# A change to a kernel

A Trainium2 kernel in raw Bass. Each change is traced through the code before it is run; then its result is given, and at the end why.

## The inputs

From the reference program:

~~~python
D_MODEL = 1024
BATCH = 1
SEQ = 256
DEPTH = 1
HEAD_DIM = 64
FOX_HEADS = 4
MLA_HEADS = 6
DIL_HEADS = 6
MLA_Q_RANK = 384
MLA_KV_RANK = 256
MLA_NOPE_DIM = 64
MLA_ROPE_DIM = 32
MLA_QK_DIM = MLA_NOPE_DIM + MLA_ROPE_DIM
MLA_V_DIM = 64
ROT_DIM = HEAD_DIM // 4
ROPE_THETA = 500000.0
DILATED_PATTERNS = ((128, 1), (512, 4), (2048, 16))
Q_BLOCK = 128
FOX_WIDTH = FOX_HEADS * HEAD_DIM
MLA_WIDTH = MLA_HEADS * MLA_V_DIM
DIL_WIDTH = DIL_HEADS * HEAD_DIM
MIX_WIDTH = FOX_WIDTH + MLA_WIDTH + DIL_WIDTH
MEM_TOKENS = 256
MEM_HEADS = 4
MEM_WIDTH = MEM_HEADS * HEAD_DIM
N_EXPERTS = 32
TOP_K = 4
D_EXPERT = 1024
SWIGLU_ALPHA = 1.702
SWIGLU_LIMIT = 7.0
MOE_CHUNK = 512
RMS_EPS = 1e-6
IN_SPLIT_SIZES = (FOX_WIDTH, FOX_WIDTH, FOX_WIDTH, FOX_HEADS,
                  MLA_Q_RANK, MLA_KV_RANK, MLA_ROPE_DIM,
                  DIL_WIDTH, DIL_WIDTH, DIL_WIDTH)
IN_SPLIT_POINTS = tuple(int(v) for v in np.cumsum(IN_SPLIT_SIZES)[:-1])
~~~

The reference program's inputs, by name, type and shape:

~~~text
x: float32 [1, 256, 1024]
mem: float32 [1, 256, 1024]
positions: int32 [1, 256]
g_mix: float32 [1, 1024]
w_in: float32 [1, 1024, 2596]
b_forget: float32 [1, 4]
g_qa: float32 [1, 64]
g_ka: float32 [1, 64]
g_cq: float32 [1, 384]
g_ckv: float32 [1, 256]
w_uq: float32 [1, 384, 576]
w_ukv: float32 [1, 256, 768]
g_qb: float32 [1, 96]
g_kb: float32 [1, 96]
g_qc: float32 [1, 64]
g_kc: float32 [1, 64]
g_group: float32 [1, 1024]
w_out: float32 [1, 1024, 1024]
g_xmem: float32 [1, 1024]
g_mem: float32 [1, 1024]
w_mq: float32 [1, 1024, 256]
w_mkv: float32 [1, 1024, 512]
g_qm: float32 [1, 64]
g_km: float32 [1, 64]
w_mo: float32 [1, 256, 1024]
g_ffn: float32 [1, 1024]
w_router: float32 [1, 1024, 32]
b_router: float32 [1, 32]
w_e1: float32 [1, 32, 1024, 2048]
b_e1: float32 [1, 32, 2048]
w_e2: float32 [1, 32, 1024, 1024]
b_e2: float32 [1, 32, 1024]
~~~

## The kernel

This version passes the check below. Parts that the changes do not touch are left out, as marked.

~~~python
import itertools
import math
import numpy as np
import concourse.bass as bass
from concourse import mybir
F32 = mybir.dt.float32
I32 = mybir.dt.int32
ALU = mybir.AluOpType
ACT = mybir.ActivationFunctionType
AX = mybir.AxisListType
P = 128
D = 1024
T = 256
NT = T // P
KC = D // P
# ... lines 16 to 24 left out
E = 32
F = 1024
SLOTS = 64
MAX_ROUNDS = T // SLOTS
# ... lines 29 to 42 left out
U_OF = {n: u for u, n in enumerate(UNIT_NAMES)}
W1_ROWS, W2_ROWS = 4, 8
W1_UNITS, W2_UNITS = KC // W1_ROWS, F // P // W2_ROWS
W1_HALVES, W2_HALVES = 2 * W1_UNITS, 2 * W2_UNITS
UNIT = 2 * F * W1_ROWS
# ... lines 48 to 53 left out
B_W1, B_W2, B_SCAT, B_GATHER, B_HID = 0, 2, 3, 5, 6
def build(nc, x, mem, positions, g_mix, w_in, b_forget, g_qa, g_ka, g_cq, g_ckv, w_uq, w_ukv,
          g_qb, g_kb, g_qc, g_kc, g_group, w_out, g_xmem, g_mem, w_mq, w_mkv, g_qm, g_km,
          w_mo, g_ffn, w_router, b_router, w_e1, b_e1, w_e2, b_e2, out):
    base = 16512
    def at(name, shape, off, dt=F32):
        return nc.alloc_sbuf_tensor_at(name, shape, dt, offset=base + off)
    ring = [at(f"ring{k}", [P, UNIT], 32768 * a) for k, a in enumerate((0, 1, 3, 4, 2))]
    win = {n: at(f"w_in_{n}", [P, KC, b - a], o) for n, (a, b, o) in CHUNKS.items()}
    cqT = at("cq_T", [P, 3, T], 61568)
    ckvT = at("ckv_T", [P, 2, T], 96256)
    wmkv = at("w_mkv_sb", [P, KC, 512], 0)
    wout = at("w_out_sb", [P, KC, D], 16384)
    mlaT = at("mla_T", [P, 2, MLA_H, T], 65536)
    dilT = at("dil_T", [P, 2, 3, T], 77824)
    Vb = at("mla_v", [P, NT, MLA_H, HD], 83968)
    QKb = at("mla_qk", [P, 2, NT, MLA_H, QK], 87040)
    sq = at("squares", [P, 2304], 87040)
    proj = at("proj", [P, NT, IN_W], 98304)
    smalls = at("small_gains", [P, 1096], 119104)
    NBs = at("mask_bias", [P, 2, 384], 123488)
    g_rows = at("gain_rows", [3 * KC, P], 126560)
    gmix_row = at("gain_mix_rows", [KC, P], 127136)
    gmix = at("gain_mix", [P, KC], 127072)
    PT2 = at("probs_T_2", [P, 2, 384], 93184)
    foxT = at("fox_T", [P, 2, 2, T], 126560)
    wukv = at("w_ukv_sb", [P, 2, MLA_H * 128], 131072)
    memx = at("mem_sb", [P, NT, D], 131072)
# ... lines 82 to 88 stand in the diff
    KVm = at("mem_kv", [P, NT, 512], 151552)
    memT = at("mem_kT", [P, 2, T], 155648)
    forget = at("forget_sums", [P, 2, T], 157696)
    SQ = at("head_squares", [P, 2, 3, T], 157696)
    qsq = at("mem_q_squares", [P, 2, T], 157696)
    qmT = at("mem_qT", [P, 2, T], 159744)
    omT = at("mem_oT", [P, 2, T], 161792)
    junk_x2 = at("squares_row", [P, D], 157696)
    Z = 163840
    X = at("x_sb", [P, NT, D], Z)
    H = at("h_sb", [P, NT, D], Z + 8192)
    OT = at("heads_T", [P, KC, T], Z + 8192)
    b1T = at("b1_T", [P, E, 16], Z + 16384)
    hot = at("hot_slot", [P, NT, SLOTS], Z + 18432)
    hotg = at("hot_gate", [P, NT, P], Z + 18944)
    hotT = at("hot_gate_T", [P, T], Z + 19968)
    spread = at("ident_folded", [P, E], Z + 18944)
    spread8 = at("ident_columns", [P, 2], Z + 19072)
    x2_slope = at("root_slope", [P, 1], Z + 19104)
    rank_iota = at("rank_iota", [P, SLOTS], Z + 19200)
# ... lines 109 to 115 left out
    ident = at("ident", [P, P], Z + 23744)
# ... lines 117 to 126 left out
                  ("b_forget", b_forget)]
    small_at = 0
    for n_, a_ in small_list:
        w_ = a_.shape[-1]
        SG[n_] = late_smalls[:, small_at:small_at + w_] if small_at < 160 else smalls[:, small_at - 160:small_at - 160 + w_]
        small_at += w_
    O = Z + 29824
    hT = at("h_T", [P, KC, T], O)
    SCR = at("scratch", [P, 2560], O + 8192)
    Sb, Pb, PTb = (SCR[:, 768 * k:768 * k + 768].rearrange("p (b n) -> p b n", b=2) for k in range(3))
    Pm = at("mem_probs", [P, NT, 4 * T], O + 8192)
    junk_x1 = Pm[:, 1, :]
    rt = at("route", [P, 8, NT, 36], O + 8192)
    gate_twice = at("gate_twice", [P, NT, 3 * E], O + 10496)
    Hs = at("hidden", [P, F], O)
    xgT = at("xg_T", [P, KC // 2, 2, SLOTS], O + 4096)
    xg = at("xg_rows", [P, D // 2], O + 6144)
    glu = at("glu", [P, KC // 2, 2, SLOTS], O + 8192)
# ... lines 145 to 150 stand in the diff
    PS = nc.alloc_psum_tensor("banks", [P, 8, 512], F32)
    sems = {}
    def S(name):
        if name not in sems:
            sems[name] = nc.alloc_semaphore(name)
        return sems[name]
    V, G, A, TE = nc.vector, nc.gpsimd, nc.scalar, nc.tensor
    REQ = {"x": 2, "latents": 4, "fox": 16, "mla": 24, "mem": 2, "dil": 24, "mem_k": 8,
           "x1_0": 1, "x1_1": 1, "x2_0": 1, "x2_1": 1}
    NREQ = sum(REQ.values())
    REQ_AT = dict(zip(REQ, itertools.accumulate(REQ.values(), initial=0)))
    REQ_NO = {n: k for k, n in enumerate(REQ)}
    def cols_of(kind, name):
        a = kind * NREQ + REQ_AT[name]
        return stat[:, a:a + REQ[name]]
    o = 4 * NREQ
    rowmax, rowsum, rowinv = stat[:, o:o + 4], stat[:, o + 4:o + 12], stat[:, o + 12:o + 16]
# ... lines 168 to 208 left out
    def row_cols(q):
        a = P * W1_ROWS * (q // W1_ROWS) + q % W1_ROWS
        return slice(a, a + W1_ROWS * (P - 1) + 1, W1_ROWS)
    def hidden_cols(q, par):
        return slice(2 * q + par, 2 * q + par + W2_ROWS * (P - 1) + 1, W2_ROWS)
    class Banks:
        def __init__(self, first):
            self.first, self.n = first, 0
        def next(self):
            self.n += 1
            return PS[:, self.first + (self.n - 1) % 4, :]
    made, turned_no, left_no = {}, {}, {}
    def bank_of(name):
        return PS[:, 4 + (made[name] - 1) % 4, :]
# ... lines 223 to 227 left out
    def _(pe):
        product, turn = Banks(4), Banks(0)
        held = [None] * 4
        def into(name, release=None):
            bank = product.next()
            made[name] = product.n
# ... lines 234 to 241 left out
        def turn_blocks(name, blocks, rows=P):
            bank = turn.next()
            turned_no[name] = turn.n
            if turn.n > 4:
                pe.wait_ge(S("turned_out"), turn.n - 4)
            for k, src in enumerate(blocks):
                ins = TE.transpose(bank[0:rows, P * k:P * k + P], src, ident[:])
            ins.then_inc(S("turned"), 1)
        def keep_busy(n):
            pe.wait_ge(S("turned_out"), turn.n - 3)
            for _ in range(n):
                TE.matmul(PS[:, turn.n % 4, 0:P], ident[:], ident[:], start=True, stop=True)
# ... lines 254 to 256 left out
        def multiply(name, lhs, rhs, n):
            bank = into(name)
            for c in range(n):
                l, r = lhs(c), rhs(c)
                ins = TE.matmul(bank[:, 0:r.shape[-1]], l, r, start=(c == 0), stop=(c == n - 1))
# ... lines 262 to 268 left out
        def scores(*names):
            banks = [into("score_" + name) for name in names]
            for a, b, q0, n in ((0, 128, 0, P), (128, 384, P, 2 * P)):
                for name, bank in zip(names, banks):
                    q, k = ATT[U_OF[name]][0:2]
                    ins = TE.matmul(bank[:, a:b], q[:, q0:q0 + P], k[:, 0:n],
# ... lines 275 to 277 left out
            if names[0][0] == "f":
                pe.wait_ge(S("mm_out"), left_no["cum"])
                for a, b, q0, n in ((0, 128, 0, P), (128, 384, P, 2 * P)):
                    for name, bank in zip(names, banks):
                        r = slice(E * U_OF[name], E * U_OF[name] + E)
                        ins = TE.matmul(bank[:, a:b], forget[r, 0, q0:q0 + P], forget[r, 1, 0:n], start=False, stop=a > 0)
# ... lines 284 to 289 left out
        def values(p):
            pe.wait_ge(S("turned_out"), turned_no["p_" + PAIRS[p][1]])
            bank = into(f"values{p}", [("v_left", 2 * p + 2)])
            for a, c, at_, (first_, last_) in ((0, 0, 0, (True, True)), (P, 0, P, (True, False)), (2 * P, 1, P, (False, True))):
                for par, name in enumerate(PAIRS[p]):
                    u = U_OF[name]
                    ins = TE.matmul(bank[64 * par:64 * par + 64, at_:at_ + P], ATT[u][2][c], probs_T(u)[:, a:a + P],
                                    start=first_, stop=last_)
            ins.then_inc(S("mm_done"), 1)
        def group_sums(g):
# ... lines 300 to 302 left out
            for t in range(NT):
                ins = TE.matmul(bank[:, t:t + 1], SQ[:, s, 0, t * P:(t + 1) * P], U[:, 2, 0:1], start=True, stop=True)
# ... lines 305 to 313 left out
        for _ in range(4):
            TE.matmul(PS[:, 3, 0:P], ident[:], ident[:], start=True, stop=True)
        pe.wait_ge(S("g_mix_in"), 16)
        bank = turn.next()
        turned_no["gmix"] = turn.n
        TE.transpose(bank[:, 0:KC], gmix_row[:], ident[0:KC, 0:KC]).then_inc(S("turned"), 1)
        pe.wait_ge(S("x0_in"), 16)
        turn_rows("x", X, 0)
        def latent_q(t, part):
            if part == 0:
                into(f"cq{t}")
            for c in range(4 * part, 4 * part + 4):
                ins = TE.matmul(bank_of(f"cq{t}")[:, 0:Q_RANK], rows(t)(c), win["cq"][:, c, :], start=(c == 0),
# ... lines 327 to 329 left out
        pe.wait_ge(S("turned_out"), turned_no["x01"])
# ... lines 331 to 336 left out
        pe.wait_ge(S("turned_out"), turned_no["x11"])
# ... lines 338 to 341 left out
        bank = turn.next()
        turned_no["gains"] = turn.n
        pe.wait_ge(S("turned_out"), turn.n - 4)
        TE.transpose(bank[:, 0:3 * KC], g_rows[:], ident[0:3 * KC, 0:3 * KC]).then_inc(S("turned"), 1)
# ... lines 346 to 355 left out
        pe.wait_ge(S("turned_out"), turned_no["ckv"])
# ... lines 357 to 371 left out
        def forget_sums():
# ... lines 373 to 375 left out
            TE.matmul(bank[:, 0:P], logs[0], U[:, 0, :], start=True, stop=True)
            TE.matmul(bank[:, P:2 * P], logs[0], U[:, 2, :], start=True, stop=False)
            TE.matmul(bank[:, P:2 * P], logs[1], U[:, 0, :], start=False, stop=True).then_inc(S("mm_done"), 1)
        into("cum")
        pe.wait_ge(S("w_in_qc_in"), 16)
        bank = into("qc0")
        for c in range(KC):
            if c == KC - 1:
                forget_sums()
            ins = TE.matmul(bank[:, 0:384], rows(0)(c), win["qc"][:, c, :], start=(c == 0), stop=(c == KC - 1))
        ins.then_inc(S("mm_done"), 1)
        pe.wait_ge(S("turned_out"), turned_no["fox1"])
# ... lines 388 to 403 left out
        pe.wait_ge(S("turned_out"), turned_no["mla12"])
# ... lines 405 to 420 left out
        pe.wait_ge(S("turned_out"), turned_no["mem01"])
# ... lines 422 to 424 left out
        pe.wait_ge(S("turned_out"), turned_no["mem11"])
# ... lines 426 to 435 left out
        pe.wait_ge(S("turned_out"), turned_no["dil1b"])
# ... lines 437 to 467 left out
        def queries(t):
            bank = into(f"q{t}", [("q_left", t + 1)])
            for j in range(2):
                for c in range(KC):
                    if j == 0 and c % 4 == 0:
                        pe.wait_ge(S("turned_out"), turned_no[f"x1_{t}{c // 4}"])
                    ins = TE.matmul(bank[:, P * j:P * j + P], wmq[:, c, P * j:P * j + P], hT[:, c, t * P:(t + 1) * P],
                                    start=(c == 0), stop=(c == KC - 1))
            ins.then_inc(S("mm_done"), 1)
        def query_sums(t):
            pe.wait_ge(S("q_squared"), t + 1)
            bank = into(f"ss{t}")
            for j in range(2):
                ins = TE.matmul(bank[:, j:4:2], qsq[:, j, t * P:(t + 1) * P], halves, start=True, stop=True)
            ins.then_inc(S("mm_done"), 1)
        def mem_scores(t):
            pe.wait_ge(S("q_left"), t + 1)
            banks = [into(f"s{par}{t}", [("mem_exped", 4 * t + 2 * par + 2)]) for par in range(2)]
            for j in range(2):
                for par in range(2):
                    r = 64 * par
                    ins = TE.matmul(banks[par][:, T * j:T * j + T], qmT[r:r + 64, j, t * P:(t + 1) * P],
# ... lines 490 to 496 left out
        def mem_values(t):
            pe.wait_ge(S("turned_out"), turned_no[f"pm{t}1"])
            bank = into(f"o{t}", [("o_left", t + 1)])
            for j in range(2):
                for c in range(2):
                    for par in range(2):
                        a = 256 + 64 * (2 * j + par)
                        b = 512 * par + 256 * j + P * c
                        ins = TE.matmul(bank[64 * par:64 * par + 64, P * j:P * j + P], KVm[:, c, a:a + 64],
                                        H[:, t, b:b + P], start=(c == 0), stop=(c == 1))
# ... lines 507 to 511 left out
        def route(t):
            bank = turn.next()
            turned_no[f"parts{t}"] = turn.n
            pe.wait_ge(S("turned_out"), turn.n - 4)
            for half in range(2):
                pe.wait_ge(S("turned_out"), turned_no[f"x2_{t}{half}"])
                for k in range(4):
                    c = 4 * half + k
                    ins = TE.matmul(bank[E * k:E * k + E, 0:P], router_w[:, c, :], hT[:, c, t * P:(t + 1) * P],
                                    start=(half == 0), stop=(half == 1))
            ins.then_inc(S("turned"), 1)
        def logits(t):
            bank = into(f"router{t}")
            pe.wait_ge(S("turned_out"), turned_no[f"parts{t}"])
            TE.matmul(bank[:, 0:E], parts[:, t, :], spread[:], start=True, stop=True).then_inc(S("mm_done"), 1)
        merge("d", 0, 0)
        merge("d", 0, 1)
        merge("d", 1, 0)
        turn_x("x1_", "wd", 0)
        merge("d", 1, 1)
        pe.wait_ge(S("w_mq_scaled"), 1)
        queries(0)
        turn_x("x1_", "wd", 1)
# ... lines 535 to 547 stand in the diff
        pe.wait_ge(S("w_mo_in"), 16)
        mem_values(0)
        mem_out(0, 0)
        mem_out(0, 1)
        turn_probs(1)
        turn_x_half("x2_", "mo", 0, 0)
        mem_values(1)
        turn_x_half("x2_", "mo", 0, 1)
        mem_out(1, 0)
        pe.wait_ge(S("router_scaled"), 1)
        route(0)
        mem_out(1, 1)
        turn_x_half("x2_", "mo", 1, 0)
        logits(0)
        turn_x_half("x2_", "mo", 1, 1)
        route(1)
        logits(1)
        mask = rt[:, 5]
        keep_busy(5)
        bank = into("ranks")
        pe.wait_ge(S("mask_ready"), 1)
        TE.matmul(bank[:, 0:E], U[:, 1, :], mask[:, 0, 0:E], start=True, stop=True)
        TE.matmul(bank[:, E:2 * E], U[:, 2, :], mask[:, 0, 0:E], start=True, stop=False)
        pe.wait_ge(S("mask_ready"), 2)
        TE.matmul(bank[:, E:2 * E], U[:, 1, :], mask[:, 1, 0:E], start=False, stop=True).then_inc(S("mm_done"), 1)
        bank = into("count", [("counted", 1)])
# ... lines 574 to 580 stand in the diff
                ins = TE.transpose(PS[0:3 * E, B_HID, P * t:P * t + P], gate_twice[:, t, :], ident[:])
            ins.then_inc(S("gates_turned"), 1)
        def gather(i):
            pe.wait_ge(S("hot_made"), i + 1)
            if not (isinstance(i, int) and i == 0):
                pe.wait_ge(S("xgT_out"), i)
            for t in range(NT):
                for h in range(2):
                    ins = TE.matmul(PS[SLOTS * h:SLOTS * h + SLOTS, B_GATHER, :], hot[:, t, :],
                                    H[:, t, 512 * h:512 * h + 512], start=(t == 0), stop=(t == NT - 1))
# ... lines 591 to 598 stand in the diff
            pe.wait_ge(S("hotg_made"), i + 1)
            for t in range(NT):
                ins = TE.transpose(PS[:, B_SCAT, t * P:(t + 1) * P], hotg[:, t, :], ident[:])
            ins.then_inc(S("hot_turned"), 1)
        def scatter(i, t, first=B_SCAT):
            pe.wait_ge(S("hotT_out"), i + 1)
            pe.wait_ge(S("y_out"), i + 1)
            if t and first == B_SCAT:
                pe.wait_ge(S("added"), NT * (i + 1) + t)
            for h in range(2):
                a = SLOTS * h
                ins = TE.matmul(PS[:, first + h, :], hotT[a:a + SLOTS, t * P:(t + 1) * P], Ys[a:a + SLOTS, :],
                                start=True, stop=True)
            ins.then_inc(S("scattered"), 1)
        def give_biases(t):
            if t:
                pe.wait_ge(S("added"), t)
            else:
                pe.wait_ge(S("gateT_out"), 1)
                pe.wait_ge(S("b2_in"), 32)
                pe.wait_ge(S("counted"), 1)
            for b in range(2):
                r = slice(64 * b, 64 * b + E)
                ins = TE.matmul(PS[:, B_SCAT + b, :], rt_gateT[r, t * P:(t + 1) * P], b2s[r, :], start=True, stop=True)
            ins.then_inc(S("scattered"), 1)
        def multiply_w1(i, units, c):
            u, j = c // W1_ROWS, c % W1_ROWS
            slot, loads, halved = units(u)
            if j == 0:
                pe.wait_ge(S(f"landed{slot}"), 16 * loads)
            if j == W1_ROWS // 2:
                pe.wait_ge(S(f"rest_landed{slot}"), 16 * halved)
            if c == 0:
# ... lines 632 to 637 stand in the diff
                    ins = TE.matmul(PS[SLOTS * h:SLOTS * h + SLOTS, B_W1 + b, :], left,
                                    ring[slot][:, 2 * F * j:2 * F * j + 2 * F]
                                    .rearrange("p (m r) -> p m r", r=16)[:, 64 * b:64 * b + 64, 8 * h:8 * h + 8],
                                    start=(c == 0), stop=(c == KC - 1))
            if j % 2:
                ins.then_inc(S("w1_used"), 1)
        def multiply_w2(i, units, pair, last=False):
            for c in (2 * pair, 2 * pair + 1):
                slot, loads, halved = units(0)
                if c == 0:
                    pe.wait_ge(S(f"landed{slot}"), 16 * loads)
                elif last and (c % 2 == 0 or c == KC - 1):
                    pe.wait_ge(S(f"last_landed{c}"), 16)
                elif c == KC // 2:
                    pe.wait_ge(S(f"rest_landed{slot}"), 16 * halved)
                if c == 0:
                    pe.wait_ge(S("act_ready"), i + 1)
                    if not (isinstance(i, int) and i == 0):
                        pe.wait_ge(S("y_out"), i)
                for h in range(2):
                    ins = TE.matmul(PS[SLOTS * h:SLOTS * h + SLOTS, B_W2, :], actT[:, c % 4, c // 4, :],
# ... lines 659 to 662 left out
        def turn_hidden(i):
            pe.wait_ge(S("hidden_out"), i + 1)
            if not (isinstance(i, int) and i == 0):
                pe.wait_ge(S("lin_summed"), i)
            for par in range(2):
                for q in range(KC // 2):
                    ins = TE.transpose(PS[:, B_HID + par, P * q:P * q + P],
                                       Hs[:, hidden_cols(q, par)], ident[:])
# ... lines 671 to 675 left out
        def step(g, q, end=False):
            i = GROUP * g + (2 + q)
            w1, w2 = (of_group(g, n, 3 if end else 2) for n in (PER_STEP * q, PER_STEP * q + W1_UNITS))
            for c in range(KC):
                multiply_w1(i, w1, c)
                if c == AT_TURN:
                    turn_hot(i - 2)
                if c in AT_SCATTER:
                    scatter(i - 2, AT_SCATTER.index(c))
                if c == AT_GATHER and not end:
                    gather(i + 1)
                if c == AT_GATHER_TURN and not end:
                    turn_gathered(i + 1)
            if end:
                turn_hidden(i)
            for k in range(KC // 2):
                multiply_w2(i - 1, w2, k)
                if end and k == 1:
                    turn_hot(i - 1)
                elif k == AT_HIDDEN:
                    turn_hidden(i)
        pe.wait_ge(S("turned_out"), turn.n)
# ... lines 698 to 704 stand in the diff
            multiply_w1(0, first(0), c)
            if c == AT_GATHER:
                gather(1)
            if c == AT_GATHER_TURN:
                turn_gathered(1)
        give_biases(0)
        for c in range(KC):
            multiply_w1(1, first(2), c)
            if c == 1:
                pe.wait_ge(S("more_known"), 1)
                turn_hidden(0)
            if c == AT_GATHER:
                gather(2)
            if c == AT_GATHER_TURN:
                turn_gathered(2)
        for k in range(KC // 2):
            multiply_w2(0, first(4), k)
            if k == 0:
# ... lines 723 to 743 left out
    def _(sp):
# ... lines 745 to 758 left out
        sp.wait_ge(S("mm_done"), made["qk1"])
        sp.dma_start(wmkv[:], w_mkv[0].rearrange("(c p) n -> p c n", p=P)).then_inc(S("w_mkv_in"), 16)
        sp.wait_ge(S("mm_done"), made["ukv11"])
        sp.dma_start(memx[:], mem[0].rearrange("(t p) d -> p t d", p=P)).then_inc(S("mem_in"), 16)
        sp.wait_ge(S("mm_done"), made["kc1"])
        sp.dma_start(wout[:], w_out[0].rearrange("(c p) n -> p c n", p=P)).then_inc(S("w_out_in"), 16)
        def load_w1(e, u, slot):
            sp.dma_start(ring[slot][:], w1_v[e, u]).then_inc(S(f"landed{slot}"), 16)
        def load_w1_half(e, u, half, slot):
            a = slice(HALF * half, HALF * half + HALF)
            sp.dma_start(ring[slot][:, a], w1_v[e, u, :, a]).then_inc(S(f"{('', 'rest_')[half]}landed{slot}"), 16)
        def load_w2(e, slot):
            sp.dma_start(ring[slot][:], w2_v[e]).then_inc(S(f"landed{slot}"), 16)
        def load_w2_half(e, half, slot):
            a = slice(HALF * half, HALF * half + HALF)
            sp.dma_start(ring[slot][:, a], w2_v[e, :, a]).then_inc(S(f"{('', 'rest_')[half]}landed{slot}"), 16)
        w1_v = w_e1[0].rearrange("e (c p j) n -> e c p (j n)", p=P, j=W1_ROWS)
        w2_v = w_e2[0].rearrange("e (p j) n -> e p (j n)", j=W2_ROWS)
        sp.wait_ge(S("mm_done"), made["vc1"])
        load_w1_half(0, 1, 1, 1)
        sp.wait_ge(S("turned"), turned_no["mem11"])
        sp.dma_start(wmq[:], w_mq[0].rearrange("(c p) n -> p c n", p=P)).then_inc(S("w_mq_in"), 16)
        sp.wait_ge(S("turned"), turned_no["dil1b"])
        sp.dma_start(wmo[:], w_mo[0].rearrange("(c p) n -> p c n", p=P)).then_inc(S("w_mo_in"), 16)
        sp.dma_start(router_w[:], w_router[0].rearrange("(c p) n -> p c n", p=P)).then_inc(S("router_in"), 16)
# ... lines 784 to 801 stand in the diff
        sp.wait_ge(S("rows_gained"), 2 * NT)
        load_w1_half(1, 1, 1, 3)
        def wait_used(g, n):
            i = GROUP * g + (2 + n // PER_STEP)
            r = n % PER_STEP
            if r < W1_UNITS:
                sp.wait_ge(S("w1_used"), W1_HALVES * i + 2 * (r + 1))
            else:
                sp.wait_ge(S("w2_used"), W2_HALVES * i)
        def load_group(g, first=False, end=False):
            for n in range(PER_STEP * GROUP):
                i = GROUP * g + (2 + n // PER_STEP)
                r, slot = n % PER_STEP, n % RING
                if first and n < RING:
                    for half in range(2):
                        if n < 2 * W1_UNITS:
                            sp.wait_ge(S("w1_used"), 2 * n + half + 1)
                        else:
# ... lines 820 to 822 left out
                        else:
                            load_w2_half(i - 1, half, slot)
# ... lines 825 to 830 left out
                if end and n // PER_STEP == GROUP - 1:
                    for half in range(2):
                        if r < W1_UNITS:
                            load_w1_half(w1_e, r, half, slot)
                        else:
                            load_w2_half(w2_e, half, slot)
                elif r < W1_UNITS:
# ... lines 838 to 856 left out
    def _(pool):
# ... lines 858 to 862 left out
        link(G.memset(ident[:], 0.0))
        G.affine_select(out=ident[:], in_=ident[:], pattern=[[-1, P]], compare_op=ALU.not_equal, fill=1.0,
# ... lines 865 to 947 left out
        pool.wait_ge(S("turned_out"), turned_no["gains"])
# ... lines 949 to 955 left out
        G.iota(iota[:], pattern=[[0, 2], [1, SLOTS]], base=0, channel_multiplier=0,
               allow_small_or_imprecise_dtypes=True)
        G.iota(rank_iota[:], pattern=[[1, SLOTS]], base=1, channel_multiplier=0, allow_small_or_imprecise_dtypes=True)
# ... lines 959 to 962 left out
        for t in range(NT):
            for half in range(2):
                a = slice(512 * half, 512 * half + 512)
                pool.wait_ge(S("mm_out"), left_no[f"mo{t}{half}"])
                G.tensor_tensor(H[:, t, a], X[:, t, a], gain0[:, a], ALU.mult).then_inc(S("rows_gained"), 1)
        pool.wait_ge(S("tables_clear"), 1)
        pool.wait_ge(S("tables_made"), 1)
        def hot_for_gather(i):
            pool.wait_ge(S("gathered"), i)
            G.tensor_copy(pick[:, 0, :], slot_of[:, :, bass.ds(i, 1)].rearrange("p t a -> p (t a)"))
            pool.drain()
            for t in range(NT):
                ins = G.tensor_scalar(hot[:, t, :], iota[:, 0:SLOTS], pick[:, 0, t:t + 1], y2[t],
                                      ALU.is_equal, ALU.mult)
            ins.then_inc(S("hot_made"), 1)
# ... lines 978 to 998 left out
    def _(act):
        turned = Banks(0)
        squares_n = [0]
        act.dma_start(gmix_row[:], g_mix[0].rearrange("(c p) -> c p", p=P)).then_inc(S("g_mix_in"), 16)
        for k, g in enumerate((g_group, g_xmem, g_ffn)):
# ... lines 1004 to 1006 left out
        def leave(name, out_ap, k, cols, rows=P):
            src = turned.next()
            assert turned.n == turned_no[name]
            act.wait_ge(S("turned"), turned.n)
            A.copy(out_ap, src[0:rows, 0:cols] if k is None else
                   src[0:rows, 0:cols].rearrange("p (a b) -> p a b", a=k)).then_inc(S("turned_out"), 1)
        def square(name, pieces):
# ... lines 1014 to 1017 left out
            for out_ap, in_ap, col in pieces:
                ins = A.activation(out_ap, in_ap, ACT.Square, accum_out=col) if col is not None else \
                    A.activation(out_ap, in_ap, ACT.Square)
            ins.then_inc(S("squared"), 1)
        def turned_rows(name, t):
            for half in range(2):
                leave(f"{name}{t}{half}", hT[:, 4 * half:4 * half + 4, t * P:(t + 1) * P], 4, 512)
        scored = [0]
        def p_leaves(name):
            u = U_OF[name]
            freed = probs_T_freed(u)
            if freed is not None:
                act.wait_ge(S("mm_done"), made[f"values{freed}"])
            leave("p_" + name, probs_T(u), None, 384)
        def values_leave(p):
# ... lines 1033 to 1035 left out
            act.wait_ge(S("mm_done"), made[f"values{p}"])
            A.activation(OT[:, p, :], src_, ACT.Copy, scale=ggroup[:, p:p + 1]).then_inc(S("v_left"), 1)
            if g == "d" and p == first_:
                act.wait_ge(S("mm_done"), made["sums_f"])
            A.activation(SQ[:, "fmd".index(g) % 2, p - first_, :], src_, ACT.Square).then_inc(S("v_left"), 1)
        def exps(name):
# ... lines 1042 to 1044 left out
            for t, (a, b) in enumerate([(0, cols - 256), (cols - 256, cols)]):
                c = 2 * (u % 2) + t
                ins = A.activation(Pb[:, u % 2, a:b], Sb[:, u % 2, a:b], ACT.Exp, bias=rowmax[:, c:c + 1],
                                   accum_out=rowsum[:, 2 * (u % 4) + t:2 * (u % 4) + t + 1])
            ins.then_inc(S("exped"), 1)
        leave("gmix", gmix[:], None, KC)
# ... lines 1051 to 1053 left out
        for _ in range(2 * NT):
            turned.next()
# ... lines 1056 to 1059 left out
        A.activation(rope[:, 5], rope[:, 3], ACT.Sin, scale=0.5)
        A.activation(rope[:, 4], rope[:, 3], ACT.Sin).then_inc(S("sines"), 1)
        src = turned.next()
        act.wait_ge(S("turned"), turned_no["gains"])
        act.wait_ge(S("turned_out"), turned_no["x11"])
        A.copy(ggroup, src[:, 0:KC])
        A.copy(gcol[:].rearrange("p k c -> p (k c)"), src[:, KC:3 * KC]).then_inc(S("turned_out"), 1)
# ... lines 1067 to 1074 left out
        for t in range(NT):
            leave(f"cq{t}", cqT[:, :, t * P:(t + 1) * P], 3, Q_RANK)
        leave("ckv", ckvT[:], 2, 512)
# ... lines 1078 to 1082 left out
        leave("fox0", foxT[:, 0], 2, 512)
        leave("fox1", foxT[:, 1], 2, 512)
        act.wait_ge(S("forget_abs"), 1)
        A.activation(fe, fe, ACT.Exp, scale=-1.0).then_inc(S("forget_exped"), 1)
        act.wait_ge(S("forget_exped"), 1)
        A.activation(fe, fe, ACT.Ln, bias=1.0).then_inc(S("forget_log"), 1)
        act.wait_ge(S("mem_in"), 16)
        square("mem", [(H[:, t, :], memx[:, t, :], cols_of(0, "mem")[:, t:t + 1]) for t in range(NT)])
# ... lines 1091 to 1099 left out
        for w in range(2):
            for pair in range(3):
                leave(f"mla{w}{pair}", mlaT[0:QK, w, 2 * pair:2 * pair + 2, :], 2, 512, QK)
# ... lines 1103 to 1115 left out
        act.wait_ge(S("mm_done"), made["vc1"])
# ... lines 1117 to 1126 left out
        for w in range(2):
            leave(f"dil{w}a", dilT[:, w, 0:2, :], 2, 512)
            leave(f"dil{w}b", dilT[:, w, 2, :], None, 256)
# ... lines 1130 to 1144 left out
        leave("mem_kT", memT[:], 2, 512)
# ... lines 1146 to 1148 left out
        def query_squares(t):
            act.wait_ge(S("q_left"), t + 1)
            A.activation(qsq[:, :, t * P:(t + 1) * P], qmT[:, :, t * P:(t + 1) * P],
                         ACT.Square).then_inc(S("q_squared"), 1)
        def mem_exps(t):
            act.wait_ge(S("probs_scaled"), t + 1)
            for par in range(2):
                for j in range(2):
                    k = 4 * t + 2 * par + j
                    A.activation(Pm[:, t, 512 * par + T * j:512 * par + T * j + T],
                                 bank_of(f"s{par}{t}")[:, T * j:T * j + T], ACT.Exp, bias=q_bias[:, k:k + 1],
                                 scale=q_y[:, k:k + 1], accum_out=q_sum[:, k:k + 1]).then_inc(S("mem_exped"), 1)
        def probs_leave(t):
            for par in range(2):
                leave(f"pm{t}{par}", H[:, t, 512 * par:512 * par + 512], None, 512)
        def square_row(name, t, last, junk_row):
            act.wait_ge(S("mm_out"), left_no[last])
            square(name, [(junk_row, X[:, t, :], cols_of(0, name))])
        act.wait_ge(S("mm_done"), made["wd01"])
        turned_rows("x1_", 0)
        square_row("x1_0", 0, "wd01", junk_x1)
        query_squares(0)
        act.wait_ge(S("mm_done"), made["wd11"])
        turned_rows("x1_", 1)
        square_row("x1_1", 1, "wd11", junk_x1)
        def o_leaves(t):
            act.wait_ge(S("mm_done"), made[f"o{t}"])
            A.copy(omT[:, :, t * P:(t + 1) * P],
# ... lines 1177 to 1183 stand in the diff
        probs_leave(1)
        square_row("x2_0", 0, "mo01", junk_x2[:])
        o_leaves(1)
        act.wait_ge(S("mm_done"), made["q1"])
        turned_rows("x2_", 0)
        leave("parts0", parts[:, 0, :], None, P)
        act.wait_ge(S("squared"), squares_n[0])
        for half in range(2):
            act.wait_ge(S("mm_out"), left_no[f"mo1{half}"])
            ins = A.activation(junk_x2[:, 512 * half:512 * half + 512], X[:, 1, 512 * half:512 * half + 512], ACT.Square,
                               accum_out=x2_half[:, half:half + 1])
            if half == 1:
                ins.then_inc(S("squared"), 1)
            leave(f"x2_1{half}", hT[:, 4 * half:4 * half + 4, P:2 * P], 4, 512)
        leave("parts1", parts[:, 1, :], None, P)
        act.wait_ge(S("logits_ready"), 1)
        for t in range(NT):
            ins = A.activation(rt[:, 4, t, 0:E], rt[:, 0, t, 0:E], ACT.Exp, bias=rt[:, 2, t, 0:1])
        ins.then_inc(S("gates_exped"), 1)
        def gates_leave():
            act.wait_ge(S("gates_turned"), 1)
            A.copy(rt_gateT[0:3 * E, :], PS[0:3 * E, B_HID, 0:T]).then_inc(S("gateT_out"), 1)
        def xg_leaves(i):
            act.wait_ge(S("gathered"), i + 1)
            if not (isinstance(i, int) and i == 0):
                act.wait_ge(S("xg_turned"), i)
            A.copy(xg[:], PS[:, B_GATHER, :]).then_inc(S("xg_out"), 1)
        def xgT_leaves(i):
            act.wait_ge(S("xg_turned"), i + 1)
            if not (isinstance(i, int) and i == 0):
                act.wait_ge(S("w1_used"), W1_HALVES * i)
            A.copy(xgT[:].rearrange("p q h s -> p (q h s)"), PS[:, B_GATHER, :]).then_inc(S("xgT_out"), 1)
        def hidden_leaves(i):
            act.wait_ge(S("w1_used"), W1_HALVES * (i + 1))
            if not (isinstance(i, int) and i == 0):
                act.wait_ge(S("hidden_turned"), i)
            A.copy(Hs[:], PS[:, B_W1:B_W1 + 2, :].rearrange("p b n -> p (b n)")).then_inc(S("hidden_out"), 1)
        def gate_leaves(i):
            act.wait_ge(S("glu_ready"), i + 1)
            if not (isinstance(i, int) and i == 0):
                act.wait_ge(S("act_ready"), i)
            A.activation(sig[:], glu[:], ACT.Sigmoid, scale=ALPHA).then_inc(S("sig_ready"), 1)
        def y_leaves(i):
            act.wait_ge(S("w2_used"), W2_HALVES * (i + 1))
            act.wait_ge(S("scattered"), NT * (i + 1))
            A.copy(Ys[:], PS[:, B_W2, :]).then_inc(S("y_out"), 1)
# ... lines 1230 to 1237 stand in the diff
        xgT_leaves(1)
        gate_leaves(0)
        xg_leaves(2)
        hidden_leaves(1)
        xgT_leaves(2)
        nn = act.value_load(more_i[0:1, 0:1], min_val=0, max_val=sum(MORE)) + E
        with act.Fori(2, nn - 1) as i:
            y_leaves(i - 2)
            gate_leaves(i - 1)
            hot_leaves(i - 2)
            xg_leaves(i + 1)
            hidden_leaves(i)
            xgT_leaves(i + 1)
        y_leaves(nn - 3)
        gate_leaves(nn - 2)
        hot_leaves(nn - 3)
        hidden_leaves(nn - 1)
# ... lines 1255 to 1260 left out
    def _(dve):
# ... lines 1262 to 1275 left out
        def take(name):
            bank = product.next()
            assert made[name] == product.n
# ... lines 1279 to 1339 left out
        def score(name):
# ... lines 1341 to 1350 left out
            for t, (a, e) in enumerate([(0, cols - 256), (cols - 256, cols)]):
# ... lines 1352 to 1361 left out
        def values(p):
            product.next()
# ... lines 1364 to 1380 left out
        dve.wait_ge(S("turned_out"), turned_no["gmix"])
        for t in range(NT):
            for half in range(2):
                n = turned_no[f"x{t}{half}"]
                dve.wait_ge(S("turned"), n)
                V.tensor_tensor(hT[:, 4 * half:4 * half + 4, t * P:(t + 1) * P],
                                PS[:, (n - 1) % 4, :].rearrange("p (c n) -> p c n", c=4),
                                gmix[:, 4 * half:4 * half + 4].unsqueeze(2).to_broadcast([P, 4, P]),
                                ALU.mult).then_inc(S("turned_out"), 1)
# ... lines 1390 to 1392 left out
        link(V.tensor_reduce(spread[:], ident[:].rearrange("p (g e) -> p e g", e=E), AX.X, ALU.add))
# ... lines 1394 to 1406 left out
        link(V.scalar_tensor_tensor(out=r, in0=kf, scalar=-c1, in1=ang, op0=ALU.mult, op1=ALU.add))
        link(V.scalar_tensor_tensor(out=r, in0=kf, scalar=-c2, in1=r, op0=ALU.mult, op1=ALU.add))
        link(V.scalar_tensor_tensor(out=r, in0=kf, scalar=-c3, in1=r, op0=ALU.mult, op1=ALU.add))
# ... lines 1410 to 1436 left out
        link(V.scalar_tensor_tensor(out=gk[:], in0=SG["g_km"], scalar=HD ** -0.5, in1=SG["g_qm"],
                                    op0=ALU.mult, op1=ALU.mult))
# ... lines 1439 to 1634 left out
        product.next()
# ... lines 1636 to 1642 left out
        product.next()
# ... lines 1644 to 1652 left out
        link(V.scalar_tensor_tensor(out=rank[:, :, 0:E], in0=b[:, 0:2 * E].rearrange("p (t e) -> p t e", t=NT),
                                    scalar=1.0, in1=mask[:, :, 0:E], op0=ALU.add, op1=ALU.mult))
        dve.sem_inc(S("mm_out"), 1)
        dve.wait_ge(S("tables_clear"), 1)
        for t in range(NT):
            ins = V.tensor_scalar(hot[:, t, :], rank_iota[:], rank[:, t, 0:1], y2[t], ALU.is_equal, ALU.mult)
        ins.then_inc(S("hot_made"), 1)
        V.tensor_scalar(slot_of[:, :, 0:E], rank[:, :, 0:E], -1.0, None, ALU.add)
        V.tensor_scalar(rt[:, 2, :, 0:1], top[:, :, 4:5], -1.0, None, ALU.mult).then_inc(S("logits_ready"), 1)
        for r in range(1, MAX_ROUNDS):
            V.tensor_scalar(slot_of[:, :, E * r:E * r + E], rank[:, :, 0:E], -1.0 - SLOTS * r, None, ALU.add)
        dve.wait_ge(S("gates_exped"), 1)
        link(V.tensor_tensor(ex[:, :, 0:E], ex[:, :, 0:E], mask[:, :, 0:E], ALU.mult))
        link(V.tensor_reduce(rt[:, 2, :, 8], ex[:, :, 0:E], AX.X, ALU.add))
        link(V.reciprocal(rt[:, 2, :, 9], rt[:, 2, :, 8]))
        V.tensor_tensor(gate[:, :, 0:E], ex[:, :, 0:E], rt[:, 2, :, 9:10].to_broadcast([P, NT, E]),
                        ALU.mult).then_inc(S("gate_ready"), 1)
        dve.wait_ge(S("gate_ready"), 1)
        V.tensor_copy(gate_twice[:, :, 0:E], gate[:, :, 0:E])
        V.tensor_copy(gate_twice[:, :, 2 * E:], gate[:, :, 0:E]).then_inc(S("gates_doubled"), 1)
# ... lines 1673 to 1678 stand in the diff
        dve.wait_ge(S("counted"), 1)
        for r in range(1, MAX_ROUNDS):
            ins = V.tensor_scalar(most[:, r:r + 1], most[:, 0:1], SLOTS * r + 0.5, float(MORE[r]), ALU.is_gt, ALU.mult)
        link(ins)
        link(V.tensor_tensor(most[:, 4:5], most[:, 1:2], most[:, 2:3], ALU.add))
# ... lines 1684 to 1689 stand in the diff
                            ALU.add).then_inc(S("added"), 1)
        def glu_sum(i):
            bias = [b1T[:, bass.ds(i % E, 1), par:16:2].rearrange("p a (h q) -> p (a q) h", h=2).unsqueeze(3)
                    .to_broadcast([P, KC // 2, 2, SLOTS]) for par in range(2)]
            hidden = [PS[:, B_HID + par, :].rearrange("p (q h s) -> p q h s", q=KC // 2, h=2) for par in range(2)]
            n = i + 1
            dve.wait_ge(S("hidden_turned"), n)
            V.tensor_tensor(glu[:], hidden[0], bias[0], ALU.add).then_inc(S("glu_summed"), 1)
            V.tensor_tensor(lin[:], hidden[1], bias[1], ALU.add).then_inc(S("lin_summed"), 1)
            dve.wait_ge(S("glu_summed"), n)
            V.tensor_scalar(glu[:], glu[:], LIMIT, None, ALU.min).then_inc(S("glu_ready"), 1)
            dve.wait_ge(S("lin_summed"), n)
            V.tensor_scalar(lin[:], lin[:], LIMIT, -LIMIT, ALU.min, ALU.max).then_inc(S("lin_ready"), 1)
            dve.wait_ge(S("lin_ready"), n)
            dve.wait_ge(S("glu_ready"), n)
            V.scalar_tensor_tensor(out=lin[:], in0=lin[:], scalar=1.0, in1=glu[:], op0=ALU.add,
                                   op1=ALU.mult).then_inc(S("glu_lin_ready"), 1)
        def activate(i):
            n = i + 1
            dve.wait_ge(S("sig_ready"), n)
            dve.wait_ge(S("glu_lin_ready"), n)
# ... lines 1711 to 1717 stand in the diff
        nn = dve.value_load(more_i[0:1, 0:1], min_val=0, max_val=sum(MORE)) + E
        with dve.Fori(2, nn) as i:
            glu_sum(i - 1)
            activate(i - 1)
            for t in range(NT):
                add(i - 2, t)
        glu_sum(nn - 1)
        activate(nn - 1)
        for t in range(NT):
            add(nn - 2, t)
        for t in range(NT):
            dve.wait_ge(S("added"), NT * nn)
            dve.wait_ge(S("scattered"), NT * nn + t + 1)
            first = (B_SCAT, B_W1)[t]
            for half in range(2):
                a = slice(512 * half, 512 * half + 512)
                V.tensor_tensor(X[:, t, a], X[:, t, a], PS[:, first + half, :], ALU.add).then_inc(S("half_done"), 1)
    block.__exit__(None, None, None)
_INS = ["x", "mem", "positions", "g_mix", "w_in", "b_forget", "g_qa", "g_ka", "g_cq", "g_ckv", "w_uq", "w_ukv",
        "g_qb", "g_kb", "g_qc", "g_kc", "g_group", "w_out", "g_xmem", "g_mem", "w_mq", "w_mkv", "g_qm", "g_km",
        "w_mo", "g_ffn", "w_router", "b_router", "w_e1", "b_e1", "w_e2", "b_e2"]
_OUTS = [((1, T, D), "float32")]
def kernel(**inputs):
# ... lines 1741 to 1750 left out
    for i, (shape, dtype) in enumerate(_OUTS):
# ... lines 1752 to 1757 left out
~~~

## The check

Each version is built for the chip and then run in the instruction-level simulator with its race detector on. The run must end, and the outputs must be finite and agree with the reference within bounds. A version can fail by a data race, a semaphore race, a deadlock, NaN or inf, wrong values, a read of memory that it has not written, or a refusal by the build. The simulator fills memory that was never written with NaN and refuses most reads of bytes that still belong to an earlier tile.

## Change 1, to the kernel above

~~~diff
--- before.py
+++ after.py
@@ -82,7 +82,6 @@
     wmq = at("w_mq_sb", [P, KC, 256], 131072)
     wuq = at("w_uq_sb", [P, 3, MLA_H * QK], 139264)
     rtmp = at("rope_tmp", [P, 2, 2, MLA_H, ROPE], 139264)
-    b1s = at("b1_rows", [E, 2 * F], 81920)
     wmo = at("w_mo_sb", [P, 2, D], 139264)
     rope = at("rope_tab", [P, 8, NT, 16], 146176)
     gain0 = at("gains", [P, D], 147456)
@@ -145,6 +144,7 @@
     lin = at("lin", [P, KC // 2, 2, SLOTS], O + 10240)
     sig = at("sig", [P, KC // 2, 2, SLOTS], O + 12288)
     actT = at("act_T", [P, KC // 2, 2, SLOTS], O + 14336)
+    b1s = at("b1_rows", [P, 2 * F // 4], O + 12288)
     Ys = at("y_sb", [P, D // 2], O + 16384)
     b2s = at("b2_sb", [P, D // 2], O + 16384)
     rt_gateT = at("gate_T", [P, T], Z + 24256)
@@ -535,13 +535,6 @@
         query_sums(0)
         mem_scores(0)
         queries(1)
-        pe.wait_ge(S("b1_in"), 16)
-        bank = turn.next()
-        turned_no["b1"] = turn.n
-        pe.wait_ge(S("turned_out"), turn.n - 4)
-        for k in range(16):
-            ins = TE.transpose(bank[:, E * k:E * k + E], b1s[:, k:k + 16 * (P - 1) + 1:16], ident[0:E, 0:E])
-        ins.then_inc(S("turned"), 1)
         turn_probs(0)
         query_sums(1)
         mem_scores(1)
@@ -574,7 +567,7 @@
         assert product.n % 4 in (0, 1), product.n
         TE.matmul(bank[:, 0:E], U[:, 2, :], mask[:, 0, 0:E], start=True, stop=False)
         TE.matmul(bank[:, 0:E], U[:, 2, :], mask[:, 1, 0:E], start=False, stop=True).then_inc(S("mm_done"), 1)
-        keep_busy(4)
+        keep_busy(2)
         def turn_gates():
             pe.wait_ge(S("gates_doubled"), 1)
             for t in range(NT):
@@ -591,8 +584,12 @@
             ins.then_inc(S("gathered"), 1)
         def turn_gathered(i):
             pe.wait_ge(S("xg_out"), i + 1)
+            if isinstance(i, int) and i == 0:
+                pe.wait_ge(S("xg_rest_out"), 1)
             for q in range(KC // 2):
                 ins = TE.transpose(PS[:, B_GATHER, P * q:P * q + P], xg[:, row_cols(q)], ident[:])
+                if isinstance(i, int) and i == 0 and q == 1:
+                    ins.then_inc(S("first_half_turned"), 1)
             ins.then_inc(S("xg_turned"), 1)
         def turn_hot(i):
             pe.wait_ge(S("added"), NT * (i + 1))
@@ -632,6 +629,8 @@
                 pe.wait_ge(S("xgT_out"), i + 1)
                 if not (isinstance(i, int) and i == 0):
                     pe.wait_ge(S("hidden_out"), i)
+            if c == 2 and isinstance(i, int) and i == 0:
+                pe.wait_ge(S("xgT_rest_out"), 1)
             left = xgT[:, c % 4, c // 4, :]
             for b in range(2):
                 for h in range(2):
@@ -698,7 +697,7 @@
         pe.wait_ge(S("mm_out"), len(left_no))
         pe.wait_ge(S("rows_gained"), 2 * NT)
         gather(0)
-        keep_busy(2)
+        keep_busy(1)
         turn_gathered(0)
         turn_gates()
         for c in range(KC):
@@ -784,18 +783,18 @@
         sp.wait_ge(S("mm_done"), made["mem_v1"])
         load_w1_half(0, 0, 0, 0)
         sp.wait_ge(S("mm_done"), made["values7"])
-        sp.dma_start(b1s[:], b_e1[0]).then_inc(S("b1_in"), 16)
         for half in range(2):
             load_w1_half(1, 0, half, 2)
-        load_w2_half(0, 0, 4)
+        for half in range(2):
+            load_w2_half(0, half, 4)
         sp.wait_ge(S("mm_done"), made["wd11"])
         load_w1_half(0, 0, 1, 0)
         load_w1_half(0, 1, 0, 1)
-        sp.wait_ge(S("turned"), turned_no["b1"])
-        load_w2_half(0, 1, 4)
         sp.wait_ge(S("turned"), turned_no["pm11"])
         for h in range(2):
             sp.dma_start(b2s[64 * h:64 * h + E, :], b_e2[0, :, 512 * h:512 * h + 512]).then_inc(S("b2_in"), 16)
+        for b in range(4):
+            sp.dma_start(b1s[E * b:E * b + E, :], b_e1[0, :, 512 * b:512 * b + 512]).then_inc(S("b1_in"), 16)
         sp.wait_ge(S("mm_done"), made["mo11"])
         load_w1_half(1, 1, 0, 3)
         sp.wait_ge(S("squared"), REQ_NO["x2_1"] + 1)
@@ -1177,7 +1176,6 @@
                    bank_of(f"o{t}")[:, 0:2 * P].rearrange("p (j n) -> p j n", j=2)).then_inc(S("o_left"), 1)
         mem_exps(0)
         query_squares(1)
-        leave("b1", b1T[:].rearrange("p e k -> p k e"), 16, 512)
         probs_leave(0)
         o_leaves(0)
         mem_exps(1)
@@ -1230,8 +1228,10 @@
         def hot_leaves(i):
             act.wait_ge(S("hot_turned"), i + 1)
             A.copy(hotT[:], PS[:, B_SCAT, 0:T]).then_inc(S("hotT_out"), 1)
-        xg_leaves(0)
-        xgT_leaves(0)
+        act.wait_ge(S("gathered"), 1)
+        A.copy(xg[:, 0:256], PS[:, B_GATHER, 0:256]).then_inc(S("xg_out"), 1)
+        act.wait_ge(S("first_half_turned"), 1)
+        A.copy(xgT[:, 0:2].rearrange("p q h s -> p (q h s)"), PS[:, B_GATHER, 0:256]).then_inc(S("xgT_out"), 1)
         gates_leave()
         xg_leaves(1)
         hidden_leaves(0)
@@ -1673,6 +1673,8 @@
         for r in range(MAX_ROUNDS):
             ins = V.tensor_copy(gate_of[:, :, E * r:E * r + E], gate[:, :, 0:E])
         ins.then_inc(S("tables_made"), 1)
+        dve.wait_ge(S("gathered"), 1)
+        V.tensor_copy(xg[:, 256:512], PS[:, B_GATHER, 256:512]).then_inc(S("xg_rest_out"), 1)
         most = rt[:, 2, 0, 12:20]
         b = take("count")
         V.tensor_reduce(most[:, 0:1], b[:, 0:E], AX.X, ALU.max).then_inc(S("counted"), 1)
@@ -1684,6 +1686,9 @@
         link(V.tensor_tensor(most[:, 4:5], most[:, 4:5], most[:, 3:4], ALU.add))
         V.tensor_copy(more_i, most[:, 4:5])
         V.tensor_scalar(more_groups, most[:, 4:5], 1.0 / GROUP, None, ALU.mult).then_inc(S("more_known"), 1)
+        dve.wait_ge(S("xg_turned"), 1)
+        V.tensor_copy(xgT[:, 2:4].rearrange("p q h s -> p (q h s)"),
+                      PS[:, B_GATHER, 256:512]).then_inc(S("xgT_rest_out"), 1)
         def add(i, t, first=B_SCAT):
             dve.wait_ge(S("scattered"), NT * (i + 1) + t + 1)
             V.tensor_tensor(X[:, t, :], X[:, t, :], PS[:, first:first + 2, :].rearrange("p b n -> p (b n)"),
@@ -1711,7 +1716,11 @@
             if not (isinstance(i, int) and i == 0):
                 dve.wait_ge(S("w2_used"), W2_HALVES * i)
             V.tensor_tensor(actT[:], lin[:], sig[:], ALU.mult).then_inc(S("act_ready"), 1)
+        dve.wait_ge(S("b1_in"), 64)
+        V.transpose(b1T[:].rearrange("p e k -> p k e"),
+                    b1s[:].rearrange("p (a k) -> p k a", k=16)).then_inc(S("b1_turned"), 1)
         add(-1, 0)
+        dve.wait_ge(S("b1_turned"), 1)
         glu_sum(0)
         activate(0)
         add(-1, 1)
~~~

### Trace

1. The hunks in order.
- `b1s` at 81920, shape [32, 2048], is removed. A new `b1s` [128, 512] sits at O+12288, the bytes of `sig`.
- The 16 TensorE transposes of `b1s`, the `b1_in` wait and `turned_no["b1"]` go, so `turn` hands out one bank fewer.
- `keep_busy(4)` becomes 2, and `keep_busy(2)` becomes 1.
- `turn_gathered(0)` waits on `xg_rest_out` and increments `first_half_turned` after q == 1, on bank B_GATHER = 5.
- `multiply_w1(0)` waits on `xgT_rest_out` at c == 2.
- SP: both w2 halves into `ring[4]` move up behind `values7`. Four `b1s` DMAs follow `pm11`, each +16 on `b1_in`.
- ScalarE loses `leave("b1")`. For step 0 it copies columns 0:256 of bank 5 into `xg`, then into `xgT[:, 0:2]`.
- VectorE copies columns 256:512 of bank 5 into `xg` (`xg_rest_out`) and into `xgT[:, 2:4]` (`xgT_rest_out`).
- VectorE gains `V.transpose` from `b1s` into `b1T`, with semaphore `b1_turned`.

2. The two copies into `xg`. `gather(0)` writes bank 5, partitions 0:64 for h = 0 and 64:128 for h = 1, all 512 columns. Its last matmul increments `gathered` to 1.
- ScalarE: `act.wait_ge(S("gathered"), 1)`, then `A.copy(xg[:, 0:256], PS[:, B_GATHER, 0:256])`.
- VectorE: `dve.wait_ge(S("gathered"), 1)`, then `V.tensor_copy(xg[:, 256:512], PS[:, B_GATHER, 256:512])`.

Both read bank 5 on all 128 partitions, so on all four quadrants. The Trainium skill, "PSUM — Partial Sum Buffer", states that two engines on one bank and quadrant collide, a ScalarE read against a VectorE read included, even on disjoint columns. The question is whether any wait orders these two reads.

3. Does VectorE wait for the ScalarE copy? That copy signals `xg_out`. VectorE's waits just before its copy are `gates_exped`, `gate_ready` and `gathered`.
- `gates_exped` is incremented by the ScalarE Exp that stands before `act.wait_ge(S("gathered"), 1)`, so it covers nothing later.
- `xg_out` has no VectorE waiter in the printed code.

Does ScalarE wait for the VectorE copy? `xg_rest_out` is waited on only in `turn_gathered` on TensorE, which runs after both copies. ScalarE's earlier wait, `logits_ready`, is incremented by VectorE well before its copy. The two reads of bank 5 are unordered on every schedule. This is a bank conflict, provided the detector counts read against read.

4. The copy into `xgT[:, 0:2]`. `turn_gathered(0)` waits for `xg_out` ≥ 1 and `xg_rest_out` ≥ 1, so all of `xg` is written and both step 2 reads are over before bank 5 is overwritten. The loop writes:
- q = 0: columns 0:128.
- q = 1: columns 128:256, then `first_half_turned` = 1.
- q = 2: columns 256:384.
- q = 3: columns 384:512, then `xg_turned` = 1.

ScalarE passes `first_half_turned` ≥ 1 and reads `PS[:, B_GATHER, 0:256]`. TensorE has no wait between q = 1 and q = 2, so it goes on writing columns 256:512 of the same bank on all 128 partitions. The old `xgT_leaves(0)` waited for `xg_turned` ≥ 1, and that wait is gone. A TensorE write now overlaps a ScalarE read of bank 5, which the same PSUM page rules out: the guard must be by bank and quadrant, not by address. This is a second conflict, and it involves a write.

5. The copy into `xgT[:, 2:4]`. VectorE waits for `xg_turned` ≥ 1, so the transposes are complete. ScalarE's read of columns 0:256 signals `xgT_out`, which VectorE does not wait on. The two reads of bank 5 can overlap here too.

6. Reuse of bank 5 and `xg` at step 1. `gather(1)` waits for `xgT_out` ≥ 1, which now covers only ScalarE's half. VectorE's read is covered by `xgT_rest_out`, waited at c == 2 of `multiply_w1(0)`. `gather(1)` is issued at c == AT_GATHER, and that constant is left out, so the order is not settled here. For the operands, `left = xgT[:, c % 4, c // 4, :]` uses q = 0 and 1 at c = 0 and 1, and q = 2 first at c = 2, behind the new wait. c = 3 to 7 follow both waits. The operand reads are ordered.

7. Deadlock. VectorE's `gathered` wait needs `gather(0)`, which needs `hot_made` ≥ 1 (incremented earlier by VectorE), `rows_gained` ≥ 4, `turned_out` and `mm_out` ≥ `len(left_no)`. The count bank is released through `counted`, and VectorE's last printed `mm_out` increment stands before `hot_made`. `xg_turned` needs `xg_out` and `xg_rest_out`, both produced before VectorE's `xg_turned` wait. `give_biases(0)` needs `counted`, produced earlier. The printed lines form no cycle.

8. The space of `b1s`. It holds 512 × 4 = 2048 bytes per partition, O+12288 to O+14336, exactly `sig`. `Pm` ends at O+8192+8192 = O+16384 and covers it: `Pm[:, 1]` starts at O+12288.
- The DMA waits for `turned` ≥ `turned_no["pm11"]`, so the transposes that read `Pm[:, 1]` are done, the same gate `b2s` uses.
- `rt` spans 8 × 2 × 36 × 4 = 2304 bytes up to O+10496, and `gate_twice` ends at O+11264. Both lie below `b1s`.
- The first write to `sig` is `gate_leaves(0)`, behind `glu_ready` ≥ 1. That comes from `glu_sum(0)`, which follows `dve.wait_ge(S("b1_turned"), 1)`.

The aliasing is ordered. Four DMAs give 64 on `b1_in`, and the wait asks for all 64.

9. The values of `b1T`. The old code gave `b1T[p, e, k] = b1[e, 16p + k]`. In the new layout `b1s[32b + e, 16a + k] = b1[e, 512b + 16a + k]`. The Trainium skill, "VectorE: DVE Perf Modes", states that the VectorE transpose works on 32×32 blocks. Each k and each partition block b is one such block, so `out[32b + a, k, e] = b1[e, 16(32b + a) + k]`, which matches with p = 32b + a. The Trainium skill does not say whether strided three-dimensional operands are accepted for this instruction, so a build refusal is a small open risk.

10. The earlier load into `ring[4]`. Its address factor is 2, so it spans 65536 to 98304. Half 1 covers 81920 to 98304: the old `b1s`, `Vb`, `QKb` and `PT2`. The removed wait on `turned_no["b1"]` protected `b1s` only. `Vb` and `PT2` are read by the `values` matmuls, and the load now stands behind `made["values7"]`, the last of eight pairs for 4 + 6 + 6 heads. That wait covers them.

11. Bank rotation. TensorE's `turn` and ScalarE's `turned` each lose one `next()`, so `assert turned.n == turned_no[name]` stays in step. `keep_busy` writes bank `turn.n % 4` behind `turned_out` ≥ `turn.n - 3`, whatever the residue. That is in banks 0 to 3, clear of bank 5.

12. Weighing. The first fault met is the unordered pair of reads of bank 5 after `gathered` = 1 (steps 2 and 3). Should read against read go unflagged, step 4 follows at once, with TensorE writing bank 5 while ScalarE reads it and no wait between them on any schedule. Step 5 comes later and is of the same kind; step 6 is left open. A refusal of `V.transpose` would come earlier but rests on nothing printed. The forecast is a data race as a PSUM bank conflict on bank 5.

Verdict before the run: it fails with a data race (chance of passing: 5 in 100).

### Result

The version failed with a data race.

~~~text
PsumBankConflict: PSUM bank conflict (core 0): Activation READ(banks) and the earlier DVE READ(banks) both use PSUM bank 5, partitions 0-31, and nothing orders them: the earlier instruction is DVE instruction #374 and engine Activation is only synchronized with DVE instructions through #360.
Prior Instruction I-4043 : DVE TensorCopy wait:S[gathered]>=1 out=[dt.float32@xg_rows_126_set+256:[[512, 128], [1, 256]]] in=[dt.float32@banks_set+2816:[[4096, 128], [1, 256]]]  update:S[xg_rest_out]++1
Current Instruction I-3211 : ACT TensorCopy wait:S[gathered]>=1 out=[dt.float32@xg_rows_126_set:[[512, 128], [1, 256]]] in=[dt.float32@banks_set+2560:[[4096, 128], [1, 256]]]  update:S[xg_out]++1
~~~

## Trying a fix

Steps 2 and 3 found this: DVE I-4043 (#374, `xg_rest_out`) and Activation I-3211 (`xg_out`) both read bank 5 after `gathered`, unordered; Activation knows DVE only through #360. Steps 4 and 5 name its siblings and step 6 leaves the order of `gather(1)` open, so TensorE gains two waits besides VectorE's one.

~~~diff
--- before.py
+++ after.py
@@ -578,4 +578,6 @@
             if not (isinstance(i, int) and i == 0):
                 pe.wait_ge(S("xgT_out"), i)
+            if isinstance(i, int) and i == 1:
+                pe.wait_ge(S("xgT_rest_out"), 1)
             for t in range(NT):
                 for h in range(2):
@@ -591,4 +593,5 @@
                 if isinstance(i, int) and i == 0 and q == 1:
                     ins.then_inc(S("first_half_turned"), 1)
+                    pe.wait_ge(S("xgT_out"), 1)
             ins.then_inc(S("xg_turned"), 1)
         def turn_hot(i):
@@ -1675,4 +1678,5 @@
         ins.then_inc(S("tables_made"), 1)
         dve.wait_ge(S("gathered"), 1)
+        dve.wait_ge(S("xg_out"), 1)
         V.tensor_copy(xg[:, 256:512], PS[:, B_GATHER, 256:512]).then_inc(S("xg_rest_out"), 1)
         most = rt[:, 2, 0, 12:20]
~~~

Bank 5 now passes from ScalarE's read to VectorE's, to transposes 0 and 1, to ScalarE's read, to transposes 2 and 3, to VectorE's read, and only then to `gather(1)`. Each new wait needs only work that does not depend on it, so no cycle appears. The operand form of `V.transpose` and the earlier load over left-out users of `ring[4]` could still hide a fault, which keeps the chance below certainty. Chance of passing: 82 in 100.

The patched version passed the check.

The run confirms that the waits together satisfy the check; it tested none of them alone, and no chip ran the patched version. It cures the fault: both engines still share the copies, but their reads of bank 5 no longer overlap, and transposes 2 and 3 no longer overlap ScalarE's read. The `xgT_rest_out` wait before `gather(1)` may be redundant, as AT_GATHER is left out, and VectorE's `gathered` wait is now implied by `xg_out`.

## Why change 1 failed

The rule that decides the case comes from the Trainium skill, "PSUM — Partial Sum Buffer": two engines may not use the same bank and quadrant at once, read against read and disjoint columns included. By that page a chip is harmed when the reads overlap: it raises `PSUM_COLLISION` and the readers mostly get wrong data. Before the change, `xg_leaves(0)` and `xgT_leaves(0)` made ScalarE the only reader of what `gather(0)` and `turn_gathered(0)` put in bank 5.

The trace in hindsight. Steps 2 and 3 decided it. The printed code corrects two details. Step 1 says both w2 halves move up behind `values7`, yet half 0 already stood there and only half 1 moves. Step 10's list of what lies in 81920 to 98304 omits, among others, the tail of `dilT` (77824 to 83968), `sq` (87040 to 96256) and `ckvT` (96256 to 98304). The result settles step 3's proviso, since the detector counts read against read. It also settles step 9's doubt: the build accepted the strided `V.transpose`, and the patched version keeps it with correct values in the simulator. The fault of step 4 and the read pair of step 5 were not reached in the failing run and were not run alone. Step 6 left the order of `gather(1)` open because AT_GATHER is not printed; the patched version makes it moot with an explicit wait on `xgT_rest_out`. Step 7 relied on left-out VectorE lines for `mm_out`, and step 10 inferred that `values7` is the last pair without the printed `PAIRS`.

To carry over. When a PSUM evacuation is split by columns across ScalarE and VectorE, or started while TensorE still writes the other columns, check whether the halves share a bank and quadrant. If they do, semaphore waits must order the accesses, directly or through another engine, because disjoint columns do not separate them.
